# A change to a kernel

A Trainium2 kernel in Tile. Each change is traced through the code before it is run; then its result is given, and at the end why.

## The inputs

From the reference program:

~~~python
D_MODEL = 1024
BATCH = 1
SEQ = 1024
DEPTH = 2
DEC_BATCH = 8
DEC_SEQ = 8
PAST_LEN = 8192
PAGE_SIZE = 128
N_MIXERS = 2
N_A_LAYERS = (DEPTH + 1) // 2
N_B_LAYERS = DEPTH // 2
D_RNN = D_MODEL
RG_BLOCKS = 16
RG_BW = D_RNN // RG_BLOCKS
CONV_W = 4
RG_C = 8.0
GLA_HEADS = 4
GLA_DK = D_MODEL // 2
GLA_DV = D_MODEL
GLA_HK = GLA_DK // GLA_HEADS
GLA_HV = GLA_DV // GLA_HEADS
GLA_RANK = 16
GLA_TAU = 16.0
GLA_CHUNK = 64
GLA_IN = 2 * GLA_DK + 2 * GLA_DV + GLA_RANK
N_MEM = 256
XA_HEADS = 4
XA_HD = D_MODEL // XA_HEADS
D_FF = 4 * D_MODEL
EPS = 1e-6
kernel_name = "hybrid_rglru_gla_memxattn_step"
~~~

The reference program's inputs, by name, type and shape:

~~~text
x_prompt: float32 [1, 1024, 1024]
x_sample: float32 [8, 8, 1024]
mem_prompt: float32 [1, 256, 1024]
state_rglru_h: float32 [1, 8, 1024]
state_rglru_conv: float32 [1, 8, 3, 1024]
state_gla_S: float32 [1, 8, 4, 128, 256]
cache_mem_k: float32 [2, 8, 256, 4, 256]
cache_mem_v: float32 [2, 8, 256, 4, 256]
norm_mix_g: float32 [2, 1024]
norm_xa_g: float32 [2, 1024]
norm_mem_g: float32 [2, 1024]
norm_mlp_g: float32 [2, 1024]
final_norm_g: float32 [1024]
rg_w_in: float32 [1, 1024, 2048]
rg_conv_w: float32 [1, 4, 1024]
rg_conv_b: float32 [1, 1024]
rg_w_a: float32 [1, 16, 64, 64]
rg_b_a: float32 [1, 1024]
rg_w_x: float32 [1, 16, 64, 64]
rg_b_x: float32 [1, 1024]
rg_lambda: float32 [1, 1024]
rg_w_out: float32 [1, 1024, 1024]
gla_w_in: float32 [1, 1024, 3088]
gla_w_a2: float32 [1, 16, 512]
gla_b_a: float32 [1, 512]
gla_norm_g: float32 [1, 256]
gla_w_out: float32 [1, 1024, 1024]
xa_wq: float32 [2, 1024, 1024]
xa_wk: float32 [2, 1024, 1024]
xa_wv: float32 [2, 1024, 1024]
xa_wo: float32 [2, 1024, 1024]
mlp_w1: float32 [2, 1024, 4096]
mlp_w2: float32 [2, 4096, 1024]
~~~

## The kernel

This version passes the check below. Parts that the changes do not touch are left out, as marked.

~~~python
import types
from contextlib import ExitStack
import concourse.bass as bass
import concourse.tile as tile
from concourse import mybir
from concourse.masks import make_identity
F32 = mybir.dt.float32
R32 = mybir.dt.float32r
U8 = mybir.dt.uint8
AF = mybir.ActivationFunctionType
OP = mybir.AluOpType
AX = mybir.AxisListType
D = 1024
NK = D // 128
EPS = 1e-6
COL = [0, 384, 768]
WID = [384, 384, 320]
PRO = [384, 384, 256]
NC = len(COL)
# ... lines 20 to 22 left out
MAXW = max(WID)
V_MIX, V_XA, V_MEM, V_MLP, V_FIN = 0, 2, 4, 6, 8
# ... lines 25 to 27 left out
def f32(ap):
    return ap.bitcast(F32)
def strided(ap, dims):
    return bass.AP(tensor=ap.tensor, offset=ap.offset, ap=[list(ap.ap[0])] + [list(d) for d in dims])
class Step:
    def __init__(self, tc, a, ctx):
        self.tc, self.nc, self.a, self.ctx = tc, tc.nc, a, ctx
        pool = lambda name, bufs=1, **kw: ctx.enter_context(tc.tile_pool(name=name, bufs=bufs, **kw))
        self.cp = pool("const")
        self.xp = pool("resid")
        self.wp = pool("weights")
        self.hp = pool("hidden")
        self.sp = pool("small")
        self.pp = pool("psum", space=bass.MemoryType.PSUM)
# ... lines 42 to 48 stand in the diff
        self.wide_out = False
        self.normed = [None] * NC
        self.rstd_done = [None] * NC
    def ps(self, tag, bufs):
        return self.pp.tile([128, 512], F32, name=tag, tag=tag, bufs=bufs)
    def pa(self):
        return self.ps("pa", 2)
# ... lines 56 to 59 left out
    def small(self, tag, cols, bufs=4):
        return self.sp.tile([128, cols], F32, name=tag, tag=tag, bufs=bufs)
    def new_phase(self, name, more_raw=0):
# ... lines 63 to 67 left out
        self.ph = self.phase_stack.enter_context(self.tc.tile_pool(name=name, bufs=1))
    def t(self, tag, shape, dtype=F32, bufs=1):
        return self.ph.tile(shape, dtype, name=tag, tag=tag, bufs=bufs)
    def mm3(self, out, lh, ll, rh, rl, first, last):
        mm = self.nc.tensor.matmul
        mm(out, lh, rh, start=first, stop=False)
        mm(out, lh, rl, start=False, stop=False)
        self.last_mm = mm(out, ll, rh, start=False, stop=last)
    def unit_list(self):
        a, u = self.a, []
        def cols(w, c0):
            for half in range(2):
                u.append(("in", w[half * 512:half * 512 + 512, c0:c0 + 256].rearrange("(k p) m -> p k m", p=128)))
        def pair(w, c0, c1):
            for half in range(2):
                r = slice(half * 512, half * 512 + 512)
                u.append(("two", (w[r, c0:c0 + 128].rearrange("(k p) m -> p k m", p=128),
                                  w[r, c1:c1 + 128].rearrange("(k p) m -> p k m", p=128))))
        def rows(w, r0):
            for i in range(2):
                u.append(("out", w[r0 + i * 128:r0 + i * 128 + 128, :]))
# ... lines 89 to 112 left out
    def pump(self, loads=None, also=None):
        nc = self.nc
        while True:
            moved = False
            n = self.n_load
            own = "raw" not in self.raw_at.values()
            more = n < self.phase_end and list(self.raw_at.values()).count("more") < self.more_raw
            if n < len(self.units) and (own or more) and (loads is None or n < loads):
                self.raw_at[n] = "raw" if own else "more"
                if own:
                    raw = self.wp.tile([128, 1024], F32, name="raw", tag="raw", bufs=1)
                else:
                    raw = self.t("raw", [128, 1024], F32, self.more_raw)
                kind, src = self.units[n]
                if kind == "in":
                    v = raw.rearrange("p (k m) -> p k m", k=4)
                    step = 2 if loads is not None else 4
                    for k in range(0, 4, step):
                        nc.sync.dma_start(v[:, k:k + step, :], src[:, k:k + step, :])
                        if loads is not None:
                            also.pop(0)()
                elif kind == "two":
                    v = raw.rearrange("p (k m) -> p k m", k=4)
                    nc.sync.dma_start(v[:, :, :128], src[0])
                    nc.sync.dma_start(v[:, :, 128:], src[1])
                else:
                    nc.sync.dma_start(raw, src)
                self.raws[n] = raw
# ... lines 141 to 143 left out
            if n < self.n_load and loads is None and (n < self.RING or n - self.RING in self.freed):
                raw = self.raws.pop(n)
                del self.raw_at[n]
                hi = self.wp.tile([128, 1024], R32, name="whi", tag="whi", bufs=self.RING)
                lo = self.wp.tile([128, 1024], R32, name="wlo", tag="wlo", bufs=self.RING)
                cols = 512 if n < 2 else 1024
                for i in range(0, 1024, cols):
                    o = slice(i, i + cols)
                    nc.scalar.copy(hi[:, o], raw[:, o])
                    nc.vector.tensor_sub(lo[:, o], raw[:, o], f32(hi[:, o]))
# ... lines 154 to 158 left out
    def get(self):
        out = []
        self.pump()
        for _ in range(2):
            n = self.n_get
            assert n in self.ready, (n, self.n_split, self.n_load)
            hi, lo = self.ready.pop(n)
            out.append((n, hi, lo))
            self.n_get += 1
        return out
    def free(self, us):
# ... lines 170 to 202 stand in the diff
                    k = half * 4 + kk
                    self.mm3(p[m][:, :w], hv[:, kk, ms], lv[:, kk, ms], self.xh[c][:, k, :], self.xl[c][:, k, :],
                             k == 0, k == 7)
        return p
    def gemm_tok(self, us, c, t0, tw, out):
        for half, (_, hi, lo) in enumerate(us):
            hv, lv = (t.rearrange("p (k m) -> p k m", k=4) for t in (hi, lo))
            for kk in range(4):
                k = half * 4 + kk
                xs = slice(t0, t0 + tw)
                mm = self.nc.tensor.matmul
                mm(out, self.xh[c][:, k, xs], hv[:, kk, :], start=k == 0, stop=False)
                mm(out, self.xh[c][:, k, xs], lv[:, kk, :], start=False, stop=False)
                mm(out, self.xl[c][:, k, xs], hv[:, kk, :], start=False, stop=k == 7)
    def gemm_out(self, us, hT, c, norm=None, last=False):
        nc, w = self.nc, WID[c]
# ... lines 219 to 224 stand in the diff
                o = p[:, (m - m0) * w:(m - m0 + 1) * w]
                for i, (_, hi, lo) in enumerate(us):
                    self.mm3(o, hi[:, ms], lo[:, ms], hh[:, i, :w], hl[:, i, :w], i == 0, i == 1)
            x = self.x[c][:, m0:m0 + per, :]
            nc.vector.tensor_add(x, x, p[:, :per * w].rearrange("p (m t) -> p m t", m=per))
            if norm is not None:
                for m in range(m0, m0 + per):
                    self.norm_tile(c, m, norm)
                    if norm == V_FIN and c:
                        self.between[c, m]()
        if last:
# ... lines 236 to 238 left out
    def queue_out(self, us, hT, c, norm):
        self.pend.append(lambda: self.gemm_out(us, hT, c, norm, c == NC - 1))
    def hidden(self):
        hh = self.hp.tile([128, 2, MAXW], R32, name="hh", tag="hh", bufs=2)
        hl = self.hp.tile([128, 2, MAXW], R32, name="hl", tag="hl", bufs=2)
        return hh, hl
    def norm_tile(self, c, m, norm):
        nc, w = self.nc, WID[c]
        x = self.x[c][:, m, :]
        if m == 0:
            self.acc[c] = self.sp.tile([128, MAXW], F32, name="acc", tag="acc", bufs=2)
            nc.scalar.activation(self.acc[c][:, :w], x, AF.Square)
        else:
            sq = self.sp.tile([128, MAXW], F32, name="sq", tag="sq", bufs=2)
            nc.scalar.activation(sq[:, :w], x, AF.Square)
            self.last_acc = (nc.vector if m % 4 == 3 and (c, norm) != (1, V_FIN) else nc.gpsimd).tensor_add(self.acc[c][:, :w], self.acc[c][:, :w], sq[:, :w])
        g = self.vec[:, m, norm:norm + 1]
        if norm == V_FIN:
            if self.on_pool(c, m):
                nc.scalar.activation(x, x, AF.Copy, scale=g)
        else:
            nc.scalar.activation(self.xh[c][:, m, :], x, AF.Copy, scale=g)
            nc.vector.scalar_tensor_tensor(self.xl[c][:, m, :], x, g, f32(self.xh[c][:, m, :]),
                                           op0=OP.mult, op1=OP.subtract)
# ... lines 263 to 271 stand in the diff
    def inv_rms(self, out, ms, rows, cols):
        nc = self.nc
        t = self.small("irms", 4)
        r, cs = out[:rows], slice(0, cols)
        nc.scalar.activation(t[:rows, cs], ms, AF.Ln, bias=self.eps[:rows, :])
        nc.scalar.activation(r, t[:rows, cs], AF.Exp, scale=-0.5)
        u = self.small("irms2", 4)
        nc.vector.scalar_tensor_tensor(u[:rows, cs], ms, EPS, r, op0=OP.add, op1=OP.mult)
        nc.vector.tensor_mul(u[:rows, cs], u[:rows, cs], r)
        nc.vector.tensor_scalar(u[:rows, cs], u[:rows, cs], -0.5, 1.5, op0=OP.mult, op1=OP.add)
        nc.vector.tensor_mul(r, r, u[:rows, cs])
    def rstd_sum(self, c, norm):
        nc, w = self.nc, WID[c]
        acc, r = self.acc[c][:, :w], self.rstd[c]
# ... lines 286 to 292 stand in the diff
            nc.scalar.copy(ah, acc)
            nc.vector.tensor_sub(al, acc, f32(ah))
            self.in_order(nc.tensor.matmul(p, self.ones_r, ah, start=True, stop=False))
            nc.tensor.matmul(p, self.ones_r, al, start=False, stop=True)
        nc.scalar.activation(r, p, AF.Ln, bias=self.eps)
        nc.scalar.activation(r, r, AF.Exp, scale=-0.5)
        u = self.sp.tile([128, MAXW], F32, name="nu", tag="acc", bufs=2)[:, :w]
        nc.vector.scalar_tensor_tensor(u, p, EPS, r, op0=OP.add, op1=OP.mult)
# ... lines 301 to 307 stand in the diff
            self.finish(c)
    def rstd_col(self, c, norm):
        nc = self.nc
        p = self.pm()
        for i, (j, t0, tw) in enumerate(TILES[c]):
            nc.tensor.matmul(p[:tw, i:i + 1], self.rstd[c][:, t0:t0 + tw], self.ident[:, 0:1], start=True, stop=True)
        j0, n = TILES[c][0][0], len(PTILES[c])
        nc.vector.tensor_copy(self.rtok[:, j0:j0 + n], p[:, 0:n])
        if c == NC - 1:
            nc.vector.tensor_copy(self.rtok[:64, 8:9], p[:64, n:n + 1])
        self.rstd_done[c] = norm
    def in_order(self, mm):
        if self.last_mm is not None:
            self.tc.add_manual_dep(mm.ins, self.last_mm.ins.name, mybir.DependencyInfo(
                mybir.DependencyClass.NoSync, mybir.DependencyReason.DATA), reason="order")
    def tok_sum(self, c):
        nc = self.nc
        p = self.pm()
        for i, (j, t0, tw) in enumerate(TILES[c]):
            mm = nc.tensor.matmul(p[:tw, i:i + 1], self.acc[c][:, t0:t0 + tw], self.ones, start=True, stop=True)
            if i == 0:
                self.in_order(mm)
        j0, n = TILES[c][0][0], len(PTILES[c])
        self.inv_rms(self.rtok[:, j0:j0 + n], p[:, 0:n], 128, n)
    def tok_row(self, c):
        nc, w = self.nc, WID[c]
        p = self.pm()
        for i, (j, t0, tw) in enumerate(TILES[c]):
            mm = nc.tensor.transpose(p[:, t0:t0 + tw], self.rtok[:tw, j:j + 1].to_broadcast([tw, 128]), self.ident[:tw, :tw])
            if i == 0:
                self.in_order(mm)
        nc.scalar.copy(self.rstd[c], p[:, :w])
    def on_pool(self, c, m):
        return c < 2 and m % (4, 2)[c] == 0
    def piece(self, c, m):
        nc, w = self.nc, WID[c]
        x = self.x[c][:, m, :]
        if self.on_pool(c, m):
            nc.gpsimd.tensor_mul(x, x, self.rstd[c])
        else:
            mul = nc.vector.scalar_tensor_tensor(x, x, self.vec[:, m, V_FIN:V_FIN + 1], self.rstd[c], op0=OP.mult, op1=OP.mult)
            if c == 1:
                self.tc.add_manual_dep(mul.ins, self.last_acc.ins.name, mybir.DependencyInfo(
                    mybir.DependencyClass.NoSync, mybir.DependencyReason.DATA), reason="order")
        if m % 2:
            nc.sync.dma_start(self.a.yT[:, m - 1:m + 1, COL[c]:COL[c] + w], self.x[c][:, m - 1:m + 1, :])
    def last_pieces(self):
        do = lambda m: lambda: self.piece(0, m)
        no = lambda: None
        first = [no, lambda: self.tok_row(0), no, do(0), do(1), do(2), do(4), do(3)]
        then = [do(5), no, do(6), no, lambda: self.tok_sum(1), do(7), lambda: self.tok_row(1), no]
        self.between = {(c, m): fn for c, fns in ((1, first), (2, then)) for m, fn in enumerate(fns)}
# ... lines 360 to 365 stand in the diff
            self.tc.add_manual_dep(load.ins, ins.ins.name, mybir.DependencyInfo(
                mybir.DependencyClass.NoSync, mybir.DependencyReason.DATA), reason="table")
    def consts(self):
        nc, a, cp = self.nc, self.a, self.cp
        self.ident = cp.tile([128, 128], F32, name="ident")
        make_identity(nc, self.ident)
        self.ones_r = cp.tile([128, 128], R32, name="ones_r")
# ... lines 373 to 377 left out
        self.rtok = cp.tile([128, 9], F32, name="rtok")
        self.vec = cp.tile([128, NK, V_N], F32, name="vec")
        nc.sync.dma_start(self.vec, a.vec)
        self.table()
        self.x = [self.xp.tile([128, NK, WID[c]], F32, name=f"x{c}") for c in range(NC)]
        self.xh = [self.xp.tile([128, NK, WID[c]], R32, name=f"xh{c}") for c in range(NC)]
        self.xl = [self.xp.tile([128, NK, WID[c]], R32, name=f"xl{c}") for c in range(NC)]
        self.rstd = [self.xp.tile([128, WID[c]], F32, name=f"rstd{c}") for c in range(NC)]
        self.acc = [None] * NC
    def mem_kv(self):
        nc, a = self.nc, self.a
        self.new_phase("kv", 2)
        memT = self.t("memT", [128, NK, 256])
        piece = lambda k: lambda: nc.sync.dma_start(memT[:, k:k + 2, :], a.memT[:, k:k + 2, :])
        piece(0)()
        self.pump(2, [piece(2), piece(4), piece(6), lambda: None])
        hi = [self.t("mh", [128, NK, 256], R32), self.xh[NC - 1]]
        lo = [self.t("ml", [128, NK, 256], R32), self.xl[NC - 1]]
        def parts(l, k):
            g = self.vec[:, k, V_MEM + l:V_MEM + l + 1]
            h = hi[l][:, k, :256]
            nc.scalar.activation(h, memT[:, k, :], AF.Copy, scale=g)
            nc.vector.scalar_tensor_tensor(lo[l][:, k, :256], memT[:, k, :], g, f32(h), op0=OP.mult, op1=OP.subtract)
        for k in range(NK):
            parts(0, k)
        acc = self.sp.tile([128, MAXW], F32, name="acc", tag="acc", bufs=2)[:, :256]
        nc.scalar.activation(acc, memT[:, 0, :], AF.Square)
        for k in range(1, NK):
            sq = self.sp.tile([128, MAXW], F32, name="sq", tag="sq", bufs=2)[:, :256]
# ... lines 407 to 410 left out
        def mem_rms():
# ... lines 412 to 416 left out
            for mt in range(2):
                nc.tensor.transpose(p[:, mt * 128:mt * 128 + 128], rs[:, mt:mt + 1].to_broadcast([128, 128]), self.ident)
            nc.scalar.copy(rsb, p[:, :256])
        tiles = [(c, m) for c in range(NC) for m in range(NK)]
        def fill(n, cs=NC - 1):
            for _ in range(n):
                if not tiles or tiles[0][0] >= cs:
                    break
                c, m = tiles.pop(0)
# ... lines 426 to 428 left out
                if m == NK - 1:
                    self.norm_end(c, V_MIX)
        n = 0
        for l in range(2):
            for is_v in range(2):
                for h in range(4):
# ... lines 435 to 439 left out
                    for half, (_, wh, wl) in enumerate(us):
                        hv, lv = (t.rearrange("p (k m) -> p k m", k=4) for t in (wh, wl))
                        for m in range(2):
                            sl = slice(m * 128, m * 128 + 128)
                            for kk in range(4):
                                first, last = half == 0 and kk == 0, half == 1 and kk == 3
                                xh, xl = hi[l][:, half * 4 + kk, :256], lo[l][:, half * 4 + kk, :256]
                                o = p[m][:, :256]
                                if is_v:
                                    mm = nc.tensor.matmul
                                    mm(o, xh[:, sl], hv[:, kk, :], start=first, stop=False)
                                    mm(o, xh[:, sl], lv[:, kk, :], start=False, stop=False)
                                    mm(o, xl[:, sl], hv[:, kk, :], start=False, stop=last)
                                else:
                                    self.mm3(o, hv[:, kk, sl], lv[:, kk, sl], xh, xl, first, last)
# ... lines 455 to 457 left out
                    s = self.hp.tile([128, 2, MAXW], F32, name="kvo", tag="hl" if n % 2 else "hh", bufs=2)[:, :, :256]
                    for m in range(2):
                        if is_v:
                            nc.scalar.activation(s[:, m, :], p[m][:, :256], AF.Copy, scale=rs[:, m:m + 1])
                        else:
                            nc.vector.tensor_mul(s[:, m, :], p[m][:, :256], rsb)
                    nc.gpsimd.dma_start((a.mem_v if is_v else a.mem_kT)[l, h].rearrange("(t p) c -> p t c", p=128), s)
                    n += 1
# ... lines 466 to 472 stand in the diff
        for m in range(0, NK, 4):
            nc.sync.dma_start(self.x[c][:, m:m + 4, :], a.xT[:, m:m + 4, COL[c]:COL[c] + WID[c]])
    def rg_consts(self):
        nc = self.nc
        lam = self.vec[:, :, V_LAM]
        t = lambda n: self.cp.tile([128, 8], F32, name=n)
# ... lines 479 to 481 left out
        nc.scalar.activation(e, e, AF.Exp, scale=-1.0)
# ... lines 483 to 495 left out
    def rg_gate_w(self, g):
        nc, a = self.nc, self.a
        hi = self.t("gwh", [128, 2, 2, 128], R32)
        lo = self.t("gwl", [128, 2, 2, 128], R32)
        for f in range(2):
            raw = self.sp.tile([128, MAXW], F32, name="gw", tag="sq", bufs=2)
            w = raw[:, :256].rearrange("p (q j) -> p q j", q=2)
            nc.gpsimd.memset(raw[:, :256], 0.0)
# ... lines 504 to 506 left out
            nc.scalar.copy(hi[:, f], w)
            nc.vector.tensor_sub(lo[:, f], w, f32(hi[:, f]))
        return hi, lo
    def rg(self, next_norm):
# ... lines 511 to 513 left out
        self.stage = self.t("stage", [128, NK, 36])
        xc, xcs = {}, {}
        def Y(us, us_o, g, c):
# ... lines 517 to 520 left out
            z = self.t("gy", [128, 2, MAXW], F32, 2)[:, :, :w]
            for f in range(2):
                nc.vector.tensor_mul(z[:, f], p[f][:, :w], self.rstd[c])
# ... lines 524 to 526 left out
            nc.vector.tensor_mul(z, z, xc.pop(c)[:, :, :w])
            hT = self.hidden()
            nc.scalar.copy(hT[0][:, :, :w], z)
            nc.vector.tensor_sub(hT[1][:, :, :w], z, f32(hT[0][:, :, :w]))
            self.queue_out(us_o, hT, c, next_norm if g == 3 else None)
        def X(us, g, c):
            self.need(c, V_MIX)
            p = self.gemm_in(us, c)
            self.need_rstd(c, V_MIX)
# ... lines 536 to 538 left out
            xc[c] = self.t("xc", [128, 2, MAXW], F32, 2)
            todo = []
            for f in range(2):
                ff = 2 * g + f
                s = self.t("xs", [128, 3 + MAXW], F32, 2)
# ... lines 544 to 547 left out
                nc.vector.tensor_mul(s[:, 3:3 + pw], p[f][:, :pw], self.rstd[c][:, :pw])
                nc.gpsimd.tensor_copy(halo[:, f, :], s[:, pw:pw + 3])
                parts = [(lambda j, s=s: s[:, j:j + pw], xc[c][:, f, :pw])]
                if c == NC - 1:
                    sv = s[:, 259:347].rearrange("p (b t) -> p b t", b=8)
                    nc.gpsimd.tensor_copy(sv[:, :, 0:3], self.vec[:, ff, V_CS:V_CS + 24].rearrange("p (b j) -> p b j", b=8))
                    nc.vector.tensor_mul(sv[:, :, 3:11], p[f][:, 256:320].rearrange("p (b t) -> p b t", b=8),
                                         self.rstd[c][:, 256:320].rearrange("p (b t) -> p b t", b=8))
                    parts.append((lambda j, sv=sv: sv[:, :, j:j + 8], xc[c][:, f, 256:320].rearrange("p (b t) -> p b t", b=8)))
                    nc.gpsimd.tensor_copy(self.stage[:, ff, 0:24].rearrange("p (b j) -> p b j", b=8), sv[:, :, 8:11])
                    nc.gpsimd.tensor_copy(self.stage[:, ff, 24:27], s[:, 256:259])
                todo.append((ff, parts))
# ... lines 560 to 566 left out
            ch = self.t("xch", [128, 2, MAXW], R32, 1)
            cl = self.t("xcl", [128, 2, MAXW], R32, 1)
            nc.scalar.copy(ch[:, :, :w], xc[c][:, :, :w])
            nc.vector.tensor_sub(cl[:, :, :w], xc[c][:, :, :w], f32(ch[:, :, :w]))
            xcs[c] = (ch, cl)
        def G(gw, g, c):
            w = WID[c]
            gh, gl = gw
            ch, cl = xcs.pop(c)
            h = xc[c][:, :, :w]
            r, i, e = (self.t(n, [128, 2, MAXW])[:, :, :w] for n in ("rt", "it", "et"))
# ... lines 578 to 583 left out
            for f in range(2):
                sc = slice(2 * g + f, 2 * g + f + 1)
                nc.scalar.activation(e[:, f], r[:, f], AF.Exp, scale=self.m8[:, sc])
                nc.scalar.activation(r[:, f], r[:, f], AF.Tanh, scale=self.p8[:, sc])
            for f in range(2):
                q = self.t("xs", [128, 3 + MAXW], F32, 2)[:, :w]
# ... lines 590 to 605 left out
            else:
                st = self.stage[:, 2 * g:2 * g + 2, :]
                nc.gpsimd.tensor_copy(st[:, :, 35], h[:, :, 255])
                nc.gpsimd.tensor_copy(st[:, :, 27:35], h[:, :, 256:320].rearrange("p f (b t) -> p f b t", b=8)[:, :, :, 7])
        for g in range(4):
            self.pop()
            us_x = self.get()
# ... lines 613 to 636 stand in the diff
        norm = V_MLP + l
        self.new_phase(f"mlp{l}", 1)
        self.wide_out = True
        for g in range(16):
            if g == 15:
                self.wide_out = False
            ua = ub = None
            outs = []
            for c in range(NC):
# ... lines 646 to 651 left out
                    self.free(ua)
                self.need_rstd(c, norm)
                hh, hl = self.hidden()
                r = self.t("r", [128, 2, MAXW], F32, 2)[:, :, :w]
                for f in range(2):
                    nc.vector.scalar_tensor_tensor(r[:, f], p[f][:, :w], 0.0, self.rstd[c], op0=OP.max, op1=OP.mult)
# ... lines 658 to 664 stand in the diff
                self.queue_out(ub, (hh, hl), c, next_norm if g == 15 else None)
    def xattn(self, l, next_norm):
        nc, a = self.nc, self.a
        norm = V_XA + l
        self.new_phase(f"xa{l}")
        qs = self.t("qs", [128, 2, 8, 32])
        nc.gpsimd.memset(qs, 0.0)
        st = {}
        def split(ch, cl, src):
            nc.scalar.copy(ch, src)
            nc.vector.tensor_sub(cl, src, f32(ch))
        def load(src, tag="kvt", bufs=8):
            t = self.t(tag, [128, 2, 256], F32, bufs)
            nc.sync.dma_start(t, src.rearrange("(t p) c -> p t c", p=128))
            return t
        def load_split(src, tag):
            raw = load(src, "kvr", 1)
            hi = self.t(tag + "h", [128, 2, 256], R32)
            lo = self.t(tag + "l", [128, 2, 256], R32)
            split(hi, lo, raw)
            return hi, lo
        def Q(h, c):
# ... lines 687 to 691 left out
            self.need_rstd(c, norm)
            pw = PRO[c]
            q = self.t("q", [128, 2, MAXW])[:, :, :pw]
            for f in range(2):
                nc.vector.scalar_tensor_tensor(q[:, f, :], p[f][:, :pw], 1.0 / 16.0, self.rstd[c][:, :pw],
                                               op0=OP.mult, op1=OP.mult)
                if c == NC - 1:
                    v8 = lambda ap: ap.rearrange("p (b t) -> p b t", b=8)
                    nc.vector.scalar_tensor_tensor(qs[:, f, :, 0:8], v8(p[f][:, 256:320]), 1.0 / 16.0,
                                                   v8(self.rstd[c][:, 256:320]), op0=OP.mult, op1=OP.mult)
            qh = self.t("qh", [128, 2, MAXW], R32)[:, :, :pw]
            ql = self.t("ql", [128, 2, MAXW], R32)[:, :, :pw]
# ... lines 704 to 716 left out
        def scores(h, c):
# ... lines 718 to 721 left out
            for b in range(0, n, 2):
                p = self.pm()
                for t in range(b, min(b + 2, n)):
                    o = p[:, (t - b) * 256:(t - b) * 256 + 256]
                    ts = slice(t * 128, t * 128 + 128)
                    for dt in range(2):
                        mm = nc.tensor.matmul
                        mm(o, qh[:, dt, ts], kh[:, dt, :], start=dt == 0, stop=False)
                        mm(o, qh[:, dt, ts], kl[:, dt, :], start=False, stop=False)
                        mm(o, ql[:, dt, ts], kh[:, dt, :], start=False, stop=dt == 1)
                softmax(p, P[:, b:min(b + 2, n), :])
            st["P", c] = P
        def p_trans(h, c):
            P = st.pop(("P", c))
# ... lines 736 to 743 left out
        def p_v(h, c):
            pw = PRO[c]
            ph_, pl = st.pop("PT")
# ... lines 747 to 773 left out
        def sample_p(h):
            P = self.t("P", [128, 3, 256])[:, 0:2, :]
            softmax(st.pop("s"), P)
            return P
        def sample_v(h, P, vals, hT):
            p = turn(P)
            pt = self.t("pt", [128, 2, 2, 128])
            nc.scalar.copy(pt, p)
            so = self.pb()
            dots(so, lambda o, s, i: pt[:, s, o, i * 32:i * 32 + 32], vals)
            ot = self.t("q", [128, 2, MAXW])[:, :, 0:256]
            nc.vector.tensor_copy(ot, so.rearrange("p (a b) -> p a b", a=2))
            p = turn(ot)
            for s in range(2):
                view = lambda t: t[:, s, 256:320].rearrange("p (o i t) -> p o i t", o=2, i=4)
                split(view(hT[0]), view(hT[1]), p[:, s].rearrange("p o (i c) -> p o i c", i=4)[:, :, :, 0:8])
        items = [(h, c) for h in range(4) for c in range(NC)]
# ... lines 791 to 797 stand in the diff
            if c == 0:
                st["v"] = load_split(a.mem_v[l, h], "v")
                uo = None
            nxt = items[n + 1] if n + 1 < len(items) else None
            tail = c == NC - 1
            if c == NC - 2:
                keys = eight(a.cache_kT, h)
# ... lines 805 to 811 stand in the diff
                vals = eight(a.cache_v, h)
                P = sample_p(h)
            else:
                self.pop()
            hT = p_v(h, c)
            if nxt:
# ... lines 818 to 820 left out
            if tail:
                sample_v(h, P, vals, hT)
                self.pop()
# ... lines 824 to 826 left out
    def gla(self, next_norm):
        nc, a = self.nc, self.a
        norm = V_MIX + 1
# ... lines 830 to 836 left out
        tri = self.t("tt", [128, MAXW], F32, 2)[:, :128]
# ... lines 838 to 840 left out
        blk = self.t("blk", [64, 8])
        nc.gpsimd.affine_select(blk, one[:64, :8], pattern=[[-8, 8]], compare_op=OP.is_ge, fill=0.0, base=0, channel_multiplier=1)
        nc.gpsimd.affine_select(blk, blk, pattern=[[8, 8]], compare_op=OP.is_ge, fill=0.0, base=7, channel_multiplier=-1)
        tri8 = self.t("ki", [128, MAXW])[:64, :64]
        nc.gpsimd.tensor_mul(tri8.rearrange("p (b t) -> p b t", b=8), tri[:64, :64].rearrange("p (b t) -> p b t", b=8),
                             blk[:, :, None].to_broadcast([64, 8, 8]))
        smk = self.t("smk", [64, 64], U8)
        nc.gpsimd.tensor_copy(smk, tri8)
        atts = [self.t(f"att{i}", [128, 128]) for i in range(3)]
        att8 = self.t("att8", [64, 64])
        for t in atts + [att8]:
            nc.gpsimd.memset(t, 0.0)
        qm = self.t("qm", [128, 8, 32])
# ... lines 854 to 862 stand in the diff
        ro = self.t("oro", [128, 9])
        def a_lo(c):
# ... lines 865 to 882 stand in the diff
            gb = self.vec[:, h, V_GB:V_GB + 1]
            t = self.t("tt", [128, MAXW], F32, 2)[:, :w]
            e = [self.t("qi", [128, MAXW]), self.t("ki", [128, MAXW]), self.t("ke", [128, MAXW])]
            m = e[1][:, :w]
            bc = self.t("tt", [128, MAXW], F32, 2)[:, :w]
            nc.scalar.activation(t, p[:, :w], AF.Abs, bias=gb)
            nc.scalar.activation(t, t, AF.Exp, scale=-1.0)
# ... lines 890 to 897 left out
            eg = self.t("eg", [128, 16], F32, 2)
            d = self.t("tt", [128, MAXW], F32, 2)
# ... lines 900 to 902 left out
            nc.scalar.activation(eg[:, 0:n], bv[:, :, 63], AF.Exp, scale=1.0 / 16.0)
            nc.scalar.activation(eg[:, 4:4 + n], bv[:, :, 127], AF.Exp, scale=1.0 / 16.0)
            nc.vector.tensor_sub(view(d), bv, bv[:, :, 63:64].to_broadcast([128, n, 128]))
            nc.scalar.activation(e[0][:, :pw], d[:, :pw], AF.Exp, scale=1.0 / 16.0)
            nc.scalar.activation(e[1][:, :pw], d[:, :pw], AF.Exp, scale=-1.0 / 16.0)
            d = self.t("tt", [128, MAXW], F32, 2)
            nc.vector.tensor_sub(view(d), bv[:, :, 127:128].to_broadcast([128, n, 128]), bv)
            if c == NC - 1:
                sv = bc[:, pw:w].rearrange("p (n t) -> p n t", t=8)
                nc.vector.tensor_sub(d[:, pw:w].rearrange("p (n t) -> p n t", t=8), sv[:, :, 7:8].to_broadcast([128, 8, 8]), sv)
                nc.scalar.activation(eg[:, 8:16], sv[:, :, 7], AF.Exp, scale=1.0 / 16.0)
                nc.scalar.activation(e[0][:, pw:w], bc[:, pw:w], AF.Exp, scale=1.0 / 16.0)
                nc.scalar.activation(e[1][:, pw:w], bc[:, pw:w], AF.Exp, scale=-1.0 / 16.0)
# ... lines 916 to 926 stand in the diff
            w = WID[c]
            p = self.gemm_in(us, c, self.pb)
            if c == NC - 1:
                self.free(us)
            qi, ki, ke, _ = Z[c]
            t = self.t("tt", [128, MAXW], F32, 2)[:, :w]
            nc.vector.scalar_tensor_tensor(t, p[0][:, :w], 128.0 ** -0.5, self.rstd[c], op0=OP.mult, op1=OP.mult)
            nc.vector.tensor_mul(qi[:, :w], qi[:, :w], t)
            t = self.t("tt", [128, MAXW], F32, 2)[:, :w]
            nc.vector.tensor_mul(t, p[1][:, :w], self.rstd[c])
            nc.vector.tensor_mul(ki[:, :w], ki[:, :w], t)
            nc.vector.tensor_mul(ke[:, :w], ke[:, :w], t)
        def core_a(h, c):
            qi, ki, ke, _ = Z[c]
            pk, p = self.pm(), self.pm()
            kT = self.t("kT", [128, MAXW]).rearrange("p (i m) -> p i m", i=3)
            for i, (j, t0, tw) in enumerate(TILES[c]):
                nc.tensor.transpose(pk[:tw, i * 128:i * 128 + 128], ke[:, t0:t0 + tw], self.ident)
            for i, (j, t0, tw) in enumerate(TILES[c]):
                nc.tensor.matmul(p[:tw, i * 128:i * 128 + tw], ki[:, t0:t0 + tw], qi[:, t0:t0 + tw], start=True, stop=True)
            for i, (j, t0, tw) in enumerate(TILES[c]):
                nc.scalar.copy(kT[:tw, i, :], pk[:tw, i * 128:i * 128 + 128])
                nc.vector.copy_predicated(att8 if j == 8 else atts[i], smk if j == 8 else pmask, p[:tw, i * 128:i * 128 + tw])
            pw = PRO[c]
            qh = self.t("qih", [128, MAXW], R32)
            ql = self.t("qil", [128, MAXW], R32)
            nc.scalar.copy(qh[:, :pw], qi[:, :pw])
            nc.vector.tensor_sub(ql[:, :pw], qi[:, :pw], f32(qh[:, :pw]))
            if c == NC - 1:
                nc.gpsimd.tensor_copy(strided(qm[:, 0, 0:1], [[128, 2], [40, 4], [1, 8]]),
                                      qi[:, 256:320].rearrange("p (g b t) -> p g b t", g=2, b=4))
            return kT, qh, ql
        def o_done(j, tw, p):
            nc.vector.tensor_copy(vo[j][:tw, :], p[:tw, :256])
# ... lines 961 to 967 stand in the diff
            for i, (j, t0, tw) in enumerate(PTILES[c]):
                if i % 2 == 0:
                    bank = self.pb()
                kv = bank[:, i % 2 * 256:i % 2 * 256 + 256]
                nc.tensor.matmul(kv, kT[:, i, :], vo[j], start=True, stop=True)
                if (c, i) == (0, 0):
                    S["cur"] = self.t("S", [128, 256])
                    nc.vector.tensor_copy(S["cur"], kv)
                    out.append(None)
                    continue
                st = S["cur"]
                sh, sl = self.t("Sh", [128, 256], R32, 2), self.t("Sl", [128, 256], R32, 2)
                nc.scalar.activation(sh, st, AF.Copy, scale=eg[:, i:i + 1])
                nc.vector.scalar_tensor_tensor(sl, st, eg[:, i:i + 1], f32(sh), op0=OP.mult, op1=OP.subtract)
                nc.vector.scalar_tensor_tensor(st, st, eg[:, 4 + i:5 + i], kv, op0=OP.mult, op1=OP.add)
                out.append((sh, sl))
            return out
        def core_b(h, c, kT, qh, ql, sts):
            eg = Z.pop(c)[3]
            mm = nc.tensor.matmul
            for i, (j, t0, tw) in enumerate(PTILES[c]):
                p = self.pm()
                o, ts = p[:, :256], slice(t0, t0 + 128)
                mm(o, atts[i], vo[j], start=True, stop=sts[i] is None)
                if sts[i] is not None:
                    sh, sl = sts[i]
                    mm(o, qh[:, ts], sh, start=False, stop=False)
                    mm(o, ql[:, ts], sh, start=False, stop=False)
                    mm(o, qh[:, ts], sl, start=False, stop=True)
                o_done(j, tw, p)
            if c == NC - 1:
# ... lines 999 to 1019 stand in the diff
            p = self.gemm_in(us, c)
            if c == NC - 1:
                self.free(us)
            gt = self.t("gt", [128, 2, MAXW])
            for f in range(2):
                nc.vector.tensor_mul(gt[:, f, :w], p[f][:, :w], self.rstd[c])
                sg = self.t("tt", [128, MAXW], F32, 2)[:, :w]
                nc.scalar.activation(sg, gt[:, f, :w], AF.Exp, scale=-1.0)
                nc.scalar.activation(sg, sg, AF.Ln, bias=1.0)
                nc.scalar.activation(sg, sg, AF.Exp, scale=-1.0)
                nc.vector.tensor_mul(gt[:, f, :w], gt[:, f, :w], sg)
            return gt
        def gate(c):
# ... lines 1033 to 1039 left out
            for j, t0, tw in TILES[c]:
                nc.scalar.activation(vo[j][:tw], vo[j][:tw], AF.Copy, scale=ro[:tw, j:j + 1])
        def T(us_o, h, c, gt):
            w = WID[c]
            hT = self.hidden()
            for dt in range(2):
                p = self.pm()
                for j, t0, tw in TILES[c]:
                    nc.tensor.transpose(p[:, t0:t0 + tw], vo[j][:tw, dt * 128:dt * 128 + 128], self.ident[:tw, :tw])
                gn = self.vec[:, dt, V_GN:V_GN + 1]
                z = gt[:, dt, :w]
                nc.vector.scalar_tensor_tensor(z, p[:, :w], gn, z, op0=OP.mult, op1=OP.mult)
                nc.scalar.copy(hT[0][:, dt, :w], z)
                nc.vector.tensor_sub(hT[1][:, dt, :w], z, f32(hT[0][:, dt, :w]))
            self.queue_out(us_o, hT, c, next_norm if h == 3 else None)
        for h in range(4):
            us = self.get()
# ... lines 1057 to 1063 stand in the diff
                    a_lo(c)
# ... lines 1065 to 1081 stand in the diff
                    ug = self.get()
                if c == NC - 1:
                    uo.extend(self.get())
# ... lines 1085 to 1091 stand in the diff
                    self.pop()
            T(uo, h, NC - 1, gt)
    def run(self):
        self.consts()
        self.unit_list()
        self.mem_kv()
        self.rg_consts()
        self.rg(V_XA)
        self.xattn(0, V_MLP)
        self.mlp(0, V_MIX + 1)
        self.gla(V_XA + 1)
        self.xattn(1, V_MLP + 1)
# ... lines 1104 to 1111 stand in the diff
        Step(tc, a, ctx).run()
_OUTS = [('yT', (128, 8, 1088)), ('mem_kT', (2, 4, 256, 256)), ('mem_v', (2, 4, 256, 256)), ('rg_state', (128, 8, 36)),
         ('S_prompt', (1, 1, 4, 128, 256)), ('S_sample', (1, 8, 4, 128, 256))]
_AS_IS = ['state_gla_S', 'rg_w_in', 'rg_w_a', 'rg_w_x', 'rg_w_out', 'gla_w_in', 'gla_w_a2', 'gla_w_out',
          'xa_wq', 'xa_wk', 'xa_wv', 'xa_wo', 'mlp_w1', 'mlp_w2']
def _rows(a):
    import numpy as np
# ... lines 1119 to 1133 left out
def collect(r):
# ... lines 1135 to 1138 left out
    return (c(y[:1024]).reshape(1, 1024, D), c(y[1024:]).reshape(8, 8, D),
# ... lines 1140 to 1142 left out
            c(st[27:35]).reshape(1, 8, D), c(st[0:24]).reshape(1, 8, 3, D), r['S_sample'])
# ... lines 1144 to 1151 left out
def kernel(**inputs):
# ... lines 1153 to 1158 left out
    return collect({name: r.results[0]["out_" + name] for name, _ in _OUTS})
~~~

## The check

Each version is built for the chip and then run in the instruction-level simulator with its race detector on. The run must end, and the outputs must be finite and agree with the reference within bounds. A version can fail by a data race, a semaphore race, a deadlock, NaN or inf, wrong values, a read of memory that it has not written, or a refusal by the build. The simulator fills memory that was never written with NaN and refuses most reads of bytes that still belong to an earlier tile. Tile gives a tile its slot at its first write; tiles of one tag take their slots in the order in which the code first writes them, while other ready work may be reordered; a deadlock over slots is found when the kernel is built.

## Change 1, to the kernel above

~~~diff
--- before.py
+++ after.py
@@ -42,7 +42,7 @@
         self.phase_stack = None
         self.phase_end = 0
         self.pend = []
-        self.defq = []
+        self.mid = []
         self.units = []
         self.n_load = self.n_split = self.n_get = 0
         self.raws, self.raw_at, self.ready, self.freed = {}, {}, {}, set()
@@ -170,33 +170,28 @@
         for n, _, _ in us:
             self.freed.add(n)
         self.pump()
-    def tick(self):
-        due, rest = [], []
-        for n, fn in self.defq:
-            (due if n <= 1 else rest).append((n - 1, fn))
-        self.defq = rest
-        for _, fn in due:
-            fn()
-    def after(self, n, fn):
-        self.defq.append((n, fn))
+    def between_halves(self):
+        if self.mid:
+            self.mid.pop(0)()
     def pop(self):
         if self.pend:
             self.pend.pop(0)()
-            self.tick()
     def need(self, c, norm):
         while self.normed[c] != norm:
             assert self.pend, (c, norm)
             self.pop()
     def need_rstd(self, c, norm):
         while self.rstd_done[c] != norm:
-            assert self.defq, (c, norm)
-            self.tick()
+            assert self.mid, (c, norm)
+            self.between_halves()
     def gemm_in(self, us, c, banks=None):
         w = WID[c]
         banks = banks or self.pa
         p = [banks(), banks()]
         for half, (_, hi, lo) in enumerate(us):
             hv, lv = (t.rearrange("p (k m) -> p k m", k=4) for t in (hi, lo))
+            if half:
+                self.between_halves()
             for m in range(2):
                 ms = slice(m * 128, m * 128 + 128)
                 for kk in range(4):
@@ -219,6 +214,8 @@
         hh, hl = hT
         per = 512 // w
         for n, m0 in enumerate(range(0, NK, per)):
+            if m0 == NK // 2 and norm != V_FIN:
+                self.between_halves()
             p = self.pm() if n % 2 and self.wide_out else self.pb()
             for m in range(m0, m0 + per):
                 ms = slice(m * 128, m * 128 + 128)
@@ -263,9 +260,9 @@
     def norm_end(self, c, norm):
         self.normed[c] = norm
         if norm != V_FIN:
-            self.after(2, lambda: self.rstd_sum(c, norm))
+            self.mid.append(lambda: self.rstd_sum(c, norm))
         elif c == 0:
-            self.after(2, lambda: self.tok_sum(0))
+            self.mid.append(lambda: self.tok_sum(0))
             self.last_pieces()
         elif c == NC - 1:
             self.rstd_sum(c, norm)
@@ -286,7 +283,7 @@
         p = self.pm()[:, :w]
         if norm == V_FIN:
             nc.tensor.matmul(p, f32(self.ones_r), acc, start=True, stop=True)
-            for m in range(NK):
+            for m in range(6):
                 self.piece(1, m)
         else:
             ah, al = (self.sp.tile([128, MAXW], R32, name=n, tag="sq", bufs=2)[:, :w] for n in ("ah", "al"))
@@ -301,7 +298,7 @@
         nc.vector.scalar_tensor_tensor(u, u, -0.5, r, op0=OP.mult, op1=OP.mult)
         nc.vector.scalar_tensor_tensor(r, u, 1.5, r, op0=OP.add, op1=OP.mult)
         if norm == V_MIX + 1:
-            self.after(1, lambda: self.rstd_col(c, norm))
+            self.mid.insert(0, lambda: self.rstd_col(c, norm))
             return
         self.rstd_done[c] = norm
         if norm == V_FIN:
@@ -360,6 +357,8 @@
     def finish(self, c):
         for m in range(NK):
             self.piece(c, m)
+            if m in (2, 3):
+                self.piece(1, m + 4)
     def table(self, ins=None):
         load = self.nc.scalar.preload_act_table_set("natural_log_exp_and_others")
         if ins is not None:
@@ -466,7 +465,6 @@
                     if l == 0:
                         parts(1, n - 1)
                     fill(2)
-                    self.tick()
         fill(NK, NC)
     def load_x(self, c):
         nc, a = self.nc, self.a
@@ -613,24 +611,20 @@
             us_o = []
             X(us_x, g, 0)
             gw = self.rg_gate_w(g)
-            self.tick()
             self.pop()
             X(us_x, g, 1)
-            self.tick()
             self.pop()
             G(gw, g, 0)
             us_y = self.get()
             Y(us_y, us_o, g, 0)
-            self.tick()
             X(us_x, g, 2)
-            self.tick()
             G(gw, g, 1)
             Y(us_y, us_o, g, 1)
-            self.tick()
             us_o.extend(self.get())
             G(gw, g, 2)
+            if g == 3:
+                self.pop()
             Y(us_y, us_o, g, 2)
-            self.tick()
         nc.gpsimd.dma_start(a.rg_state, self.stage)
     def mlp(self, l, next_norm):
         nc = self.nc
@@ -658,7 +652,6 @@
                 nc.scalar.activation(r, r, AF.Square)
                 nc.scalar.copy(hh[:, :, :w], r)
                 nc.vector.tensor_sub(hl[:, :, :w], r, f32(hh[:, :, :w]))
-                self.tick()
                 self.pop()
                 if c == 0:
                     ub = self.get()
@@ -791,7 +784,6 @@
         st["k"] = load_split(a.mem_kT[l, 0], "k")
         self.need(0, norm)
         Q(0, 0)
-        self.tick()
         self.pop()
         scores(0, 0)
         for n, (h, c) in enumerate(items):
@@ -805,7 +797,6 @@
             if nxt:
                 self.need(nxt[1], norm)
                 Q(*nxt)
-                self.tick()
             p_trans(h, c)
             if tail:
                 sample_s(h, keys)
@@ -854,9 +845,11 @@
         nc.gpsimd.memset(qm, 0.0)
         awr = self.t("tt", [128, MAXW], F32, 2)[:, :128].rearrange("p (k m) -> p k m", k=NK)
         nc.sync.dma_start(awr, w_in[:, 3072:3088].rearrange("(k p) m -> p k m", p=128))
-        awp = self.t("kT", [128, MAXW], R32)[:, :256].rearrange("p (k m) -> p k m", k=NK)
-        nc.scalar.copy(awp[:, :, 0:16], awr)
-        nc.vector.tensor_sub(awp[:, :, 16:32], awr, f32(awp[:, :, 0:16]))
+        awp = self.t("gt", [128, 2, MAXW], R32).rearrange("p f t -> p (f t)").rearrange("p (k m) -> p k m", k=NK)
+        av = awp.rearrange("p k (r m) -> p k r m", r=3)
+        wide = awr[:, :, None, :].to_broadcast([128, NK, 3, 16])
+        nc.scalar.copy(av[:, :, :, 0:16], wide)
+        nc.vector.tensor_sub(av[:, :, :, 16:32], wide, f32(av[:, :, :, 0:16]))
         vo = [self.t(f"vo{j}", [128, 256]) for j in range(9)]
         aT, Z, S, s0s = {}, {}, {}, {}
         ss = self.t("oss", [128, 9])
@@ -865,18 +858,24 @@
             w = WID[c]
             p = self.pm()
             for k in range(NK):
-                nc.tensor.matmul(p[:32, :w], awp[:, k, :], self.xh[c][:, k, :], start=k == 0, stop=False)
-                nc.tensor.matmul(p[:32, :w], awp[:, k, :], self.xl[c][:, k, :], start=False, stop=k == NK - 1)
+                nc.tensor.matmul(p[:96, :w], awp[:, k, :], self.xh[c][:, k, :], start=k == 0, stop=False)
+                nc.tensor.matmul(p[:96, :w], awp[:, k, :], self.xl[c][:, k, :], start=False, stop=k == NK - 1)
             self.need_rstd(c, norm)
             tag = "sq" if c < 2 else "acc"
-            aT[c] = self.sp.tile([128, MAXW], F32, name="aT", tag=tag, bufs=2)[:32, :w]
-            nc.vector.tensor_mul(aT[c], p[:32, :w], self.rstd[c][:32, :])
+            aT[c] = self.sp.tile([128, MAXW], R32, name="aT", tag=tag, bufs=2)[:96, :w]
+            t = self.t("tt", [128, MAXW], F32, 2)[:96, :w]
+            nc.vector.tensor_mul(t, p[:96, :w], self.rstd[c][:96, :])
+            nc.scalar.copy(aT[c], t)
+            nc.vector.tensor_sub(aT[c][32:64, :], t[32:64, :], f32(aT[c][32:64, :]))
         def z_chain(h, c):
             w = WID[c]
             if c == 0:
-                Z["w"] = wa2 = self.t("wa2", [32, 128], F32, 1)
-                for i in range(2):
-                    nc.sync.dma_start(wa2[i * 16:i * 16 + 16, :], a.gla_w_a2[0, :, h * 128:h * 128 + 128])
+                raw = self.t("wa2r", [96, 128])
+                for i in range(6):
+                    nc.sync.dma_start(raw[i * 16:i * 16 + 16, :], a.gla_w_a2[0, :, h * 128:h * 128 + 128])
+                Z["w"] = wa2 = self.t("wa2", [96, 128], R32)
+                nc.scalar.copy(wa2, raw)
+                nc.vector.tensor_sub(wa2[64:96, :], raw[64:96, :], f32(wa2[64:96, :]))
             wa2 = Z["w"]
             p = self.pm()
             nc.tensor.matmul(p[:, :w], wa2, aT[c], start=True, stop=True)
@@ -916,11 +915,18 @@
             nc.scalar.activation(e[2][:, :w], d[:, :w], AF.Exp, scale=1.0 / 16.0)
             Z[c] = (*e, eg)
         def V(us, h, c):
+            def out(j, tw, p):
+                self.need_rstd(c, norm)
+                nc.scalar.activation(vo[j][:tw, :], p[:tw, :256], AF.Copy, scale=self.rtok[:tw, j:j + 1])
+            last = None
             for j, t0, tw in TILES[c]:
                 p = self.pa()
                 self.gemm_tok(us, c, t0, tw, p[:tw, :256])
-                self.need_rstd(c, norm)
-                nc.scalar.activation(vo[j][:tw, :], p[:tw, :256], AF.Copy, scale=self.rtok[:tw, j:j + 1])
+                self.between_halves()
+                if last:
+                    out(*last)
+                last = j, tw, p
+            out(*last)
             if c == NC - 1:
                 self.free(us)
         def QK(us, h, c):
@@ -961,7 +967,7 @@
             nc.scalar.activation(p[:tw, :256], p[:tw, :256], AF.Square, accum_out=ss[:tw, j:j + 1])
         def load_s0(h, b):
             s0 = self.t("s0", [128, 2, 256], F32, 4)
-            nc.sync.dma_start(s0, a.state_gla_S[0, b:b + 2, h].rearrange("b k v -> k b v"))
+            nc.sync.dma_start(s0, a.state_gla_S[0, :, h].rearrange("(g b) k v -> b k g v", g=2)[b])
             s0s[b] = s0
         def states(c, kT):
             eg, out = Z[c][3], []
@@ -999,21 +1005,21 @@
                 nc.gpsimd.dma_start(a.S_prompt[0, 0, h], S.pop("cur"))
                 po = self.pm()
                 mm(po[:64, :256], att8, vo[8][:64, :], start=True, stop=False)
-                for b in range(8):
-                    g = b // 4 * 32
-                    mm(po[g:g + 32, :256], qm[:, b, :], s0s[b // 2 * 2][:, b % 2, :], start=False, stop=b % 4 == 3)
-                for b in range(0, 8, 2):
+                for b in range(4):
+                    for i in range(2):
+                        mm(po[i * 32:i * 32 + 32, :256], qm[:, b + 4 * i, :], s0s[b][:, i, :], start=False, stop=b == 3)
+                for b in range(4):
                     s0 = s0s.pop(b)
                     km = self.t("km", [64, 2, 128], F32, 2)
                     nc.vector.tensor_mul(km, kT[:64, 2:3, :].to_broadcast([64, 2, 128]),
-                                         blk[:, b:b + 2, None].to_broadcast([64, 2, 128]))
+                                         blk[:, b::4, None].to_broadcast([64, 2, 128]))
                     p = self.pb()
                     for i in range(2):
                         mm(p[:, i * 256:i * 256 + 256], km[:, i, :], vo[8][:64, :], start=True, stop=True)
                     for i in range(2):
-                        nc.vector.scalar_tensor_tensor(s0[:, i, :], s0[:, i, :], eg[:, 8 + b + i:9 + b + i],
+                        nc.vector.scalar_tensor_tensor(s0[:, i, :], s0[:, i, :], eg[:, 8 + b + 4 * i:9 + b + 4 * i],
                                                        p[:, i * 256:i * 256 + 256], op0=OP.mult, op1=OP.add)
-                    nc.gpsimd.dma_start(a.S_sample[0, b:b + 2, h].rearrange("b k v -> k b v"), s0)
+                    nc.gpsimd.dma_start(a.S_sample[0, :, h].rearrange("(g b) k v -> b k g v", g=2)[b], s0)
                 o_done(8, 64, po)
         def G(us, h, c):
             w = WID[c]
@@ -1057,7 +1063,6 @@
             for c in range(NC):
                 self.need(c, norm)
                 V(us, h, c)
-                self.tick()
                 self.pop()
             if h == 0:
                 for c in range(NC):
@@ -1065,17 +1070,15 @@
             z_chain(h, 0)
             us = self.get()
             QK(us, h, 0)
-            self.tick()
             ug, uo, gt = None, [], None
             for c in range(NC):
                 if c == NC - 1:
-                    for b in range(0, 8, 2):
+                    for b in range(4):
                         load_s0(h, b)
                 core = core_a(h, c)
                 if c + 1 < NC:
                     z_chain(h, c + 1)
                     QK(us, h, c + 1)
-                    self.tick()
                 if c:
                     T(uo, h, c - 1, gt)
                 if ug is None:
@@ -1085,7 +1088,6 @@
                     self.pop()
                 sts = states(c, core[0])
                 gt = G(ug, h, c)
-                self.tick()
                 core_b(h, c, *core, sts)
                 gate(c)
                 if c == NC - 1:
@@ -1104,8 +1106,8 @@
         self.mlp(1, V_FIN)
         while self.pend:
             self.pop()
-        while self.defq:
-            self.tick()
+        while self.mid:
+            self.between_halves()
         self.phase_stack.close()
 def hybrid_step(tc, a):
     with ExitStack() as ctx:
~~~

### Trace

1. The hunks, in order.
- `__init__`: `defq` becomes `mid`.
- `tick`/`after` become `between_halves`, which pops one `mid` entry. `pop` no longer ticks. `need_rstd` drains `mid`. `gemm_in` calls `between_halves` before half 1.
- `gemm_out`: calls it at `m0 == NK // 2` unless `V_FIN`.
- `norm_end`: appends `rstd_sum`/`tok_sum(0)` to `mid`.
- `rstd_sum`: `range(6)` pieces of chunk 1; `rstd_col` is inserted at the front of `mid`. `finish` takes pieces 6 and 7.
- `mem_kv`, `rg`, `mlp`, `xattn`, `gla`: `tick()` calls removed; `rg` gains one `pop` at g == 3.
- `gla`: `awp` moves to tag "gt" with 96 columns; `aT` becomes R32 on 96 partitions; `wa2r` and `wa2` are [96,128]; `V` delays evacuation by a tile; the s0 pairs become (b, b+4).
- `run`: drains `mid` at the end.

2. The `awp` shapes. [128,2,384] flattens to 768 = 8 x 96, and r=3 gives m=32. `wide` is [128,8,3,16], and it fills 0:16 with hi and 16:32 with lo. The tile is last read in `a_lo`, at h == 0, before `G` first writes "gt". This place closes by code order.

3. The a2 product. Rows r*32..r*32+31 of `p[:96]` hold the hi and lo shares of a. `aT[c][32:64]` becomes the remainder and `wa2[64:96]` the weight remainder. The three blocks are w_hi·a_hi, w_hi·a_lo and w_lo·a_hi, which is the intended split. Both SBUF inputs of each subtraction start on the same partition (32 or 64), so the Trainium skill's warning on VectorE inputs that start in different quadrants does not apply.

4. The state pairs. `"(g b) k v -> b k g v"` with g=2, indexed `[b]`, gives [128,2,256]: batches b and b+4. For b=0 the matmuls use `qm[:,0]` into rows 0:32 and `qm[:,4]` into rows 32:64; for b=3 they use 3 and 7 with stop. `blk[:, b::4, None]` picks the same two batches, `eg` uses columns 8+b and 12+b, and the store uses the same view. The indices agree throughout.

5. `V` with tag "pa", two slots. Tile 0 takes slot 0 and tile 1 slot 1; then `out(*last)` reads slot 0 before tile 2 is written. For c=0 at h=0 the calls after tiles 0 and 1 can run `rstd_sum` and `rstd_col`, and `need_rstd` drains whatever is left before `rtok` is read. Every rstd of this norm is therefore finished before `a_lo` parks `aT[0]` and `aT[1]` in both "sq" slots. No fault is found here.

6. The final pieces. Does `tok_sum(0)` precede `tok_row(0)`, which `between[1,1]` calls? With one entry in `pend`, `gemm_out(15,0)` pops at c=1, `gemm_in(15,2)` then runs `tok_sum(0)` between its halves, and the pop of `(15,1)` follows. The queue depth depends partly on lines left out. Under the old two-tick delay a depth of one was also what put `tok_sum` before `tok_row`. Pieces 0-5 run in `rstd_sum`, while 6 and 7 run in `finish` at m=2 and m=3; `m % 2` at 7 stores 6:8.

7. Which order does the tag "acc" need? `self.sp.tile(..., tag="acc", bufs=2)` is allocated at `m == 0` of each chunk, and `rstd_sum` reads `acc[c]` through `nc.scalar.copy(ah, acc)` and `tensor_sub(al, acc, ...)`. With two slots, the third chunk's accumulator cannot be first written until chunk 0's has been read. The copies `ah` and `al` themselves take tag "sq", also two slots.
In `gemm_out` this holds: `rstd_sum(0)` runs in the middle of chunk 1's output, before chunk 2's `m == 0`.

8. The same question in `mem_kv`, whose `self.tick()` is gone. Its matmuls are written inline as `self.mm3(...)` and `mm(...)`, not through `gemm_in`, and no printed line there calls `between_halves`. The unchanged lines left out cannot name it, since it did not exist before; they could at most reach it through `need_rstd` or a pop, and nothing printed suggests that.
The loop runs 2 x 2 x 4 = 16 trips, and each does `fill(2)`. `fill` stops at chunk 2, so chunks 0 and 1 (16 tiles) are used up after eight trips if filling begins at once. At m = 7 of each, `norm_end(c, V_MIX)` appends to `mid`. After the loop `mid` holds `rstd_sum(0)` and `rstd_sum(1)`, neither run.

9. Then comes `fill(NK, NC)`: eight tiles of chunk 2. The body of `fill` is partly left out, but `norm_tile` is what writes `acc[c]` and `xh[c]`, which `norm_end` and `X` need.
The first writes of "acc" in code order are the memory accumulator (slot 0), acc0 (slot 1), acc1 (slot 0, once the memory one is released) and acc2 (slot 1, once acc0 is released). Acc0 has later accessors: the `ah` copy and the `al` subtraction of `rstd_sum(0)`. Those are written only when `rg` reaches `X(us_x, g, 0)` and its `gemm_in` calls `between_halves`, after all of chunk 2.

10. Can the scheduler hoist the `ah` copy ahead of acc2 and so free acc0? Its tile has tag "sq", and first writes within a tag keep code order. Before it stand sq(2,1) to sq(2,7). Sq(2,1) and sq(2,2) can fill both slots, but each is released only after `tensor_add(self.acc[c], self.acc[c], sq)`, which needs acc2 written. Sq(2,3) therefore never gets a slot, and neither does `ah`.
The cycle is: acc2 waits for the release of acc0; that waits for `ah` and `al`; those wait for sq(2,3) to sq(2,7); those wait for adds into acc2. Reordering other ready work does not break it, because every link is a slot or a data dependency.

11. Would the old text have avoided it? There the per-trip `self.tick()` ran each `rstd_sum` two ticks after its `norm_end`: chunk 0's about trip 5, chunk 1's about trip 9, both before `fill(NK, NC)`. The removed line is the one that kept the order of step 7.

12. Remaining places. At g == 3 of `rg` the added `pop` precedes `Y` of chunk 2, and a `pop` with an empty `pend` does nothing. In `gemm_in` the interposed `rstd_sum` uses `pm`, while the printed calls use `pa` or `pb`, so the open accumulation keeps its own bank. The slot count of `pm` and the `mlp` call are left out.

13. Weighing. The arithmetic of the split a2 product, the state pairing and the final pieces hold up. The slot cycle on "acc" and "sq" at the end of `mem_kv` occurs on every schedule and is met when the kernel is built, before anything runs. The remaining doubt is the three lines left out of `fill`, which might force an rstd. The forecast is a deadlock over slots.

Verdict before the run: it deadlocks (chance of passing: 8 in 100).

### Result

The version deadlocked.

~~~text
DeadlockException: Deadlock detected!
Tile acc_1352 (needed by I-1353, InstActivation from kernel.py::247) is waiting for a slot of tag 'acc' (without tag= or offset=, a tile's tag is its name) of pool 'small' (bufs=2); all of that tag's slots are held by acc_270, acc_583.
Tile sq_1366 (needed by I-1367, InstActivation from kernel.py::250) is waiting for a slot of tag 'sq' (without tag= or offset=, a tile's tag is its name) of pool 'small' (bufs=2); all of that tag's slots are held by sq_1356, sq_1361.
Tile raw_1784 (needed by I-1785, InstDMACopy from kernel.py::131) is waiting for a slot of tag 'raw' (without tag= or offset=, a tile's tag is its name) of pool 'rg' (bufs=1); all of that tag's slots are held by raw_1425.
Tile pa_1529 (needed by I-1531, InstMatmult from kernel.py::73) is waiting for a slot of tag 'pa' (without tag= or offset=, a tile's tag is its name) of pool 'psum' (bufs=2); all of that tag's slots are held by pa_1427, pa_1428.
Tile raw_1778 (needed by I-1779, InstDMACopy from kernel.py::131) is waiting for a slot of tag 'raw' (without tag= or offset=, a tile's tag is its name) of pool 'weights' (bufs=1); all of that tag's slots are held by raw_1346.
Tile whi_1774 (needed by I-1776, InstTensorCopy from kernel.py::152) is waiting for a slot of tag 'whi' (without tag= or offset=, a tile's tag is its name) of pool 'weights' (bufs=4); all of that tag's slots are held by whi_1270, whi_1276, whi_1336, whi_1342.
If the tiles on a line above must be live at the same time, raise bufs= for their tag or give some of them another tag.
  line 1159, in kernel: build(nc, arrays)
  line 1152, in build: with tile.TileContext(nc) as tc:
~~~

## Trying a fix

Steps 8 to 10 found it: `acc_1352` is chunk 2's accumulator, likely kept out by chunks 0 and 1 (`acc_270`, `acc_583`), and `sq_1366` waits behind `sq_1356` and `sq_1361`. `mem_kv` must drain `mid` before `fill(NK, NC)`; once per trip restores the removed call's place.

~~~diff
--- before.py
+++ after.py
@@ -466,4 +466,5 @@
                         parts(1, n - 1)
                     fill(2)
+                    self.between_halves()
         fill(NK, NC)
     def load_x(self, c):
~~~

Each chunk's `rstd_sum` is now written in the trip that ends its norm, so both accumulators can be released before chunk 2 needs one. The printed end of a trip has no open accumulation, so its `pm` bank should be free. Chunk 2's sum still waits for `gemm_in` in `rg`, where no third accumulator follows. Left-out lines, the space for `wa2r` and the queue depth before `tok_row(0)` remain risks; a pass is likely. Chance of passing: 83 in 100.

The patched version passed the check.

The run confirms that the build now ends and the checked values agree; the patched version was not run on a chip. The patch cures the fault for the check. "must drain `mid`" is too strong: only `rstd_sum(0)` has to be written before chunk 2. The sums stand at a trip's end, which gives up their place between matmul halves; the printed `for half` loop of `mem_kv` is another place, untested. No hunk was tested alone.

## Why change 1 failed

The rule comes from the check's statement of Tile: tiles of one tag are first written in code order, and each needs a free slot. The last reader of a tile that holds a slot may be written after a tile that waits for that slot, since ready work may be reordered, but only if that reader does not itself depend on the waiting tile. Here it did: the `ah` copy needs a slot of tag "sq" behind chunk 2's squares, and those slots are released only by adds into chunk 2's accumulator. The per-trip `self.tick()` protected `mem_kv`: it wrote the sum of chunk 0 before `fill(NK, NC)`.

On a chip. The build stops while the instructions are being ordered, so no program exists and nothing reaches a chip.

The trace in hindsight. The forecast was right, and steps 8 to 10 decided it. Step 11's trips 5 and 9 recount correctly for fills that begin at the first trip. Two wordings are too narrow. Step 7 puts `rstd_sum(0)` in the middle of chunk 1's output, while by step 6's own order a `gemm_in` can run it sooner; the order it needs still holds. Step 8's "at most" leaves out that a left-out line could also call `gemm_in` or `gemm_out`. Step 8 rested partly on left-out lines of `mem_kv` and `fill`; the deadlock bears out that they run no sum early enough. Step 6 rested on queue depth in left-out `mlp` lines; the failing run says nothing on it, and the patched version passed with those lines unaltered.

To carry over. When deferred work moves from a per-trip tick to calls placed inside particular functions, check every loop that lost the tick for a remaining call, and whether the deferred readers can still run before the tile that needs their slot: follow the slots that the readers themselves take, and see that none of them waits for that tile.
